# A change to a kernel

A Trainium2 kernel in raw Bass. Each change is traced through the code before it is run; then its result is given, and at the end why.

## The inputs

From the reference program:

~~~python
D_MODEL = 2048
BATCH = 1
SEQ = 256
DEPTH = 2
F32 = jnp.float32
ALPHA = (2.0 * DEPTH) ** 0.25
BETA = (8.0 * DEPTH) ** -0.25
RWKV_HEAD_DIM = 64
RWKV_DIM = D_MODEL // 2
RWKV_HEADS = RWKV_DIM // RWKV_HEAD_DIM
DECAY_LORA = 96
ICL_LORA = 96
GATE_LORA = 256
W_DECAY_SCALE = 0.606531
RWKV_GN_EPS = 64e-5
RWKV_SHIFT_COLS = 3 * RWKV_DIM + DECAY_LORA + ICL_LORA + GATE_LORA
GLA_HEADS = 4
GLA_VDIM = D_MODEL // 2
GLA_KDIM = GLA_VDIM // 2
GLA_DK = GLA_KDIM // GLA_HEADS
GLA_DV = GLA_VDIM // GLA_HEADS
GLA_GATE_LORA = 16
GLA_GATE_NORMALIZER = 16.0
GLA_CHUNK = 64
AB_IN = RWKV_SHIFT_COLS + 2 * GLA_KDIM + GLA_VDIM + GLA_GATE_LORA + GLA_VDIM
AB_OUT = RWKV_DIM + GLA_VDIM
DIFF_HEAD_DIM = 64
DIFF_V_DIM = 2 * DIFF_HEAD_DIM
DIFF_HEADS = D_MODEL // DIFF_V_DIM
DIFF_Q_DIM = DIFF_HEADS * 2 * DIFF_HEAD_DIM
DIFF_VDIM_TOT = DIFF_HEADS * DIFF_V_DIM
Q_BLOCK = 128
ROPE_THETA = 10000.0
D_FF = -(-(8 * D_MODEL) // (3 * 256)) * 256
N_EVEN = (DEPTH + 1) // 2
~~~

The reference program's inputs, by name, type and shape:

~~~text
x: float32 [1, 256, 2048]
c: float32 [1, 2048]
ada_w: float32 [2, 2, 2048, 6144]
ada_b: float32 [2, 2, 6144]
ln_g: float32 [2, 2, 2048]
ln_b: float32 [2, 2, 2048]
ffn_w_in: float32 [2, 2048, 11264]
ffn_w_out: float32 [2, 5632, 2048]
ab_w_in: float32 [1, 2048, 6608]
ab_w_out: float32 [1, 2048, 2048]
rwkv_mu: float32 [1, 3520]
rwkv_w0: float32 [1, 2, 1024]
rwkv_w_up: float32 [1, 2, 96, 1024]
rwkv_a0: float32 [1, 1024]
rwkv_a_up: float32 [1, 96, 1024]
rwkv_g_up: float32 [1, 256, 1024]
rwkv_k_k: float32 [1, 1024]
rwkv_k_a: float32 [1, 1024]
rwkv_r_k: float32 [1, 16, 64]
rwkv_gn_g: float32 [1, 1024]
rwkv_gn_b: float32 [1, 1024]
gla_gate_up: float32 [1, 2, 16, 512]
gla_gate_b: float32 [1, 2, 512]
gla_norm_g: float32 [1, 256]
diff_w_in: float32 [1, 2048, 6144]
diff_w_out: float32 [1, 2048, 2048]
diff_lambda: float32 [1, 4, 64]
diff_subln_g: float32 [1, 128]
~~~

## The kernel

This version passes the check below. Parts that the changes do not touch are left out, as marked.

~~~python
from contextlib import ExitStack
import numpy as np
import concourse.bass as bass
from concourse import mybir
ALU = mybir.AluOpType
ACT = mybir.ActivationFunctionType
F32 = mybir.dt.float32
F32R = mybir.dt.float32r
AX_X = mybir.AxisListType.X
P = 128
D = 2048
SEQ = 256
# ... lines 13 to 20 left out
PAIRS = RW // P
# ... lines 22 to 38 left out
NCH = SEQ // CH
NU = 2 * NCH
LEVELS = 6
# ... lines 42 to 53 left out
C_ID, C_ONES, C_HEADS, C_SCORE, C_GLA, C_LEVEL, C_RESET, C_COS, C_SIN = (
    0, 128, 256, 384, 640, 896, 896 + 2 * LEVELS * CH, 896 + 2 * LEVELS * CH + SEQ, 896 + 2 * LEVELS * CH + SEQ + 64)
C_I2 = C_SIN + 64
C_N = C_I2 + CH
def constants():
# ... lines 59 to 69 left out
    for d in range(2):
        for lv in range(LEVELS):
            b = 1 << lv
            row, col = (p % CH)[:, None], np.arange(CH)[None, :]
            if d != (lv > 0):
                row, col = CH - 1 - row, CH - 1 - col
            m = (row // (2 * b) == col // (2 * b)) & (row // b % 2 == 0) & (col // b % 2 == 1)
            at = C_LEVEL + (d * LEVELS + lv) * CH
# ... lines 78 to 86 left out
def build_trunk(nc, x_in, c_in, ada_w, ada_b, ln_g, ln_b, ffn_w_in, ffn_w_out, ab_w_in, ab_w_out,
# ... lines 88 to 90 left out
    with ExitStack() as ctx:
        def sb(name, shape, dt=F32, stack=ctx):
            return stack.enter_context(nc.sbuf_tensor("s_" + name, shape, dt))
        def sem(name):
            return ctx.enter_context(nc.semaphore(name))
# ... lines 96 to 152 left out
        R_GB = sb("R_GB", [P, 2, NU, P], stack=r2)
        R_AT = sb("R_AT", [P, 2, NU, 2, CH], stack=r2)
        R_VV = sb("R_VV", [P, 2, NCH, CH], stack=r2)
        R_C0 = sb("R_C0", [P, NU, CH], stack=r2)
        R_W = sb("R_W", [P, NU, CH], stack=r2)
        R_V = sb("R_V", [P, NU, CH], stack=r2)
        R_Q = sb("R_Q", [P, NU, CH], stack=r2)
        R_WF = sb("R_WF", [P, NU, CH], stack=r2)
        R_U = sb("R_U", [P, NU, CH], stack=r2)
# ... lines 162 to 201 left out
        R_KR = rawf[:, 0:3 * NU * P].rearrange("p (b u n) -> p b u n", b=3, n=P)
        R_GA = rawf[:, 3 * NU * P:6 * NU * P].rearrange("p (b u n) -> p b u n", b=3, n=P)
        R_up = rawf[:, 6 * NU * P:6 * NU * P + 5 * P].rearrange("p (a n) -> p a n", n=P)
        R_lora = rawf[:, 6 * NU * P + 5 * P:6 * NU * P + 5 * P + 4 * SEQ].rearrange("p (j t) -> p j t", t=SEQ)
# ... lines 206 to 210 left out
        pa = ctx.enter_context(nc.psum_tensor("pa", [P, 2, W], F32))
        pb = ctx.enter_context(nc.psum_tensor("pb", [P, 2, W], F32))
        py = ctx.enter_context(nc.psum_tensor("py", [P, 2, W], F32))
        pt = ctx.enter_context(nc.psum_tensor("pt", [P, 2, W], F32))
        L1, L2, L3 = py[:, 0], pt[:, 0], pa[:, 0]
        C1, C2 = pb[:, 0], pb[:, 1]
        P1, P2, P3 = py[:, 1], pt[:, 1], pa[:, 1]
        G_gate, G_qk = (P2, P1, P3, P2), (L2, L1, L2, P2)
# ... lines 219 to 224 left out
        level_masks = cst[:, C_LEVEL:C_LEVEL + 2 * LEVELS * CH].rearrange("p (d l n) -> p d l n", d=2, l=LEVELS)
        eye2 = cst[:, C_I2:C_I2 + CH]
        def level_mask(lv):
            return level_masks[:, :, lv].unsqueeze(2).to_broadcast((P, 2, NCH, CH))
# ... lines 229 to 232 left out
        def flat(tile):
            return tile[:].rearrange("p u n -> p (u n)")
# ... lines 235 to 265 left out
        lora_turned = sem("lora_turned")
        lora_padded = sem("lora_padded")
        lora_mixed = sem("lora_mixed")
        lora_ready = sem("lora_ready")
        bd_zero = sem("bd_zero")
        passed = sem("passed")
        up_in = sem("up_in")
        rk_turned = sem("rk_turned")
        zf_ready = sem("zf_ready")
        rkv_mixed = sem("rkv_mixed")
        v_turned = sem("v_turned")
        uv_ready = sem("uv_ready")
        sq_ready = sem("sq_ready")
        ss_done = sem("ss_done")
        ss_clamped = sem("ss_clamped")
        rn_ready = sem("rn_ready")
        q_ready = sem("q_ready")
        bonus_done = sem("bonus_done")
        up_done = sem("up_done")
        up_act = sem("up_act")
        logs_ready = sem("logs_ready")
        exps_ready = sem("exps_ready")
        ab_ready = sem("ab_ready")
        scores_done = sem("scores_done")
        g_ready = sem("g_ready")
        ab_turned = sem("ab_turned")
        abt_ready = sem("abt_ready")
        q_done = sem("q_done")
        qc_ready = sem("qc_ready")
        first_ready = sem("first_ready")
        bonus_out = sem("bonus_out")
# ... lines 297 to 303 stand in the diff
        ybd_ready = sem("ybd_ready")
        yt_done = sem("yt_done")
        gg_turned = sem("gg_turned")
        gg_ready = sem("gg_ready")
        og_ready = sem("og_ready")
        gla_in = sem("gla_in")
        head_done = sem("head_done")
        g_logit = sem("g_logit")
        g_turned = sem("g_turned")
        g_qk = sem("g_qk")
        g_gate = sem("g_gate")
        g_x = sem("g_x")
        g_soft = sem("g_soft")
        g_logs = sem("g_logs")
        g_exps = sem("g_exps")
        g_prod = sem("g_prod")
        g_att = sem("g_att")
        g_kdt_done = sem("g_kdt_done")
        g_kdt = sem("g_kdt")
        g_attm = sem("g_attm")
        g_kv = sem("g_kv")
        g_states = sem("g_states")
        g_o = sem("g_o")
        g_sq = sem("g_sq")
        g_var = sem("g_var")
        g_rstd = sem("g_rstd")
        g_on = sem("g_on")
        g_oT = sem("g_oT")
        split_hi = sem("split_hi")
        split_lo = sem("split_lo")
        ln_in = sem("ln_in")
# ... lines 335 to 392 left out
        def high(act, c, s, width=W):
            act.wait_ge(raw_in[s], c * 16 + (16 * len(JOBS) + 16))
            act.wait_ge(unit_done, c * 4 + s + 1)
            act.activation(wh[:, s % 2, :, 0:width], raw[:, s, :, 0:width], ACT.Copy).then_inc(hi_done, 1)
# ... lines 397 to 434 left out
        def part_cols(pe, g, bank=None):
# ... lines 436 to 442 left out
        def part_store(dve, g, bank=None):
# ... lines 444 to 462 left out
        def cond_store(dve, j, bank=None):
# ... lines 464 to 468 left out
        def multiply(pe, c, s, lhs, bank, width=W, start=True, stop=True, tile0=None, k0=None,
                     free=None):
# ... lines 471 to 486 left out
        def project(pe, c, n, lhs, done, free, bank, width=W, call=None, between=None, ready=None):
# ... lines 488 to 517 left out
        def turn_act(act, call, c, groups=range(0, 8)):
            shift = small[:, 16:32] if call else ada[:, 0, 0:16]
            for g in groups:
# ... lines 521 to 531 left out
                act.activation(hth[:, k - 1], htmp[:, g % 2, 0], ACT.Copy).then_inc(h_hi, 1)
# ... lines 533 to 597 left out
        def split_act(act, call):
            for g in range(KT // 2):
                act.activation(hth[:, 2 * g:2 * g + 2], xf[:, 2 * g:2 * g + 2], ACT.Copy).then_inc(split_hi, 1)
# ... lines 601 to 605 left out
        def gate_pe(pe, n, g, bank, late=False):
# ... lines 607 to 617 left out
        def gate_act(act, n, g, bank):
            act.wait_ge(gate_mm, n * 4 + g + 1)
            act.activation(gate_bc[:, g * W:(g + 1) * W], bank, ACT.Copy, bias=1.0).then_inc(gate_out, 1)
# ... lines 621 to 681 left out
        def out_act(act, c0, n0, n, ahead=0):
            end_load(act, n)
            for q in range(4):
                for s in range(4):
                    if q or s >= ahead:
                        high(act, c0 + q, s)
                    if q and s == 0:
                        act.wait_ge(pa_done, n0 + q)
                        act.activation(ysum[:, 0, (q - 1) * W:q * W], pa[:, 0], ACT.Copy).then_inc(pa_free, 1)
                        act.wait_ge(unit_done, (c0 + q) * 4 + 2)
                        act.activation(ysum[:, 1, (q - 1) * W:q * W], pa[:, 1], ACT.Copy).then_inc(pa_free, 1)
# ... lines 693 to 742 left out
        def in_act(act, c0, dest):
            with act.Fori(0, 11) as t:
                high(act, t + c0 + 1, 0)
                act.wait_ge(pa_done, t + c0 + 1 - PA_SKIP[c0])
                act.activation(dest[:, 0, bass.ds(t * W, W)], pa[:, 0], ACT.Copy).then_inc(pa_free, 1)
                act.wait_ge(unit_done, t * 4 + 4 * c0 + 6)
                act.wait_ge(x_scaled, 2)
                act.activation(dest[:, 1, bass.ds(t * W, W)], pa[:, 1], ACT.Copy).then_inc(pa_free, 1)
# ... lines 751 to 755 left out
            act.activation(dest[:, 0, 11 * W:12 * W], pa[:, 0], ACT.Copy).then_inc(pa_free, 1)
            act.wait_ge(unit_done, 4 * (c0 + 11) + 6)
            act.activation(dest[:, 1, 11 * W:12 * W], pa[:, 1], ACT.Copy).then_inc(pa_free, 1)
# ... lines 759 to 780 left out
        def ffn_act(act, c0, f, n_pa, n):
# ... lines 782 to 794 left out
            def turned(g):
                act.wait_ge(gu_turned, g + 1)
                act.activation(guh[:, 0:2].rearrange("p k t -> p (k t)"), pt[:, 0], ACT.Copy)
                act.activation(guh[:, 2:4].rearrange("p k t -> p (k t)"), pb[:, 0], ACT.Copy).then_inc(guh_ready, 1)
# ... lines 799 to 1056 left out
        def _(act):
            act.wait_ge(tab_turned, 1)
            act.activation(tab[:], pa[:, 0, 0:T_N], ACT.Copy).then_inc(tab_copied, 1)
# ... lines 1060 to 1066 left out
            for c in range(ABC):
# ... lines 1068 to 1071 left out
                act.activation(z[:, 0, cols], pa[:, 0, 0:width_of(c)], ACT.Copy).then_inc(front_free, 1)
                act.wait_ge(unit_done, 2 * c + 4)
                act.activation(z[:, 1, cols], pa[:, 1, 0:width_of(c)], ACT.Copy).then_inc(front_free, 1)
# ... lines 1075 to 1081 left out
            act.activation(R_pad[0:LORA, 0:2, 1:1 + SEQ], py[0:LORA, 0].rearrange("p (j t) -> p j t", t=SEQ), ACT.Copy)
            act.activation(R_pad[:, 2:4, 1:1 + SEQ], py[:, 1].rearrange("p (j t) -> p j t", t=SEQ),
                           ACT.Copy).then_inc(lora_padded, 1)
# ... lines 1085 to 1095 left out
            def z_copy(m):
# ... lines 1097 to 1099 left out
                act.activation(R_zf[:, 0:2, 1:1 + SEQ], P1.rearrange("p (j t) -> p j t", t=SEQ), ACT.Copy)
                act.activation(R_zf[:, 2, 1:1 + SEQ], P2[:, 0:SEQ], ACT.Copy)
# ... lines 1102 to 1114 left out
            def rates(n):
# ... lines 1116 to 1121 left out
                act.activation(R_g[:, n % 4], P1[:, SEQ:W], ACT.Copy).then_inc(up_act, 1)
            def square(n):
                act.wait_ge(rkv_mixed, n + 1)
                if n:
                    act.wait_ge(ss_done, n)
                act.activation(R_sq[:], R_rk[:, 1], ACT.Square, scale=neg[:, n:n + 1]).then_inc(sq_ready, 1)
            def norm_ln(n):
                act.wait_ge(ss_clamped, n + 1)
                act.activation(R_rn[:], R_rn[:], ACT.Ln)
                act.drain()
            def norm_exp(n):
                act.activation(R_rn[:], R_rn[:], ACT.Exp, scale=-0.5).then_inc(rn_ready, 1)
            def exps(n):
                act.wait_ge(logs_ready, n + 1)
                if n:
                    act.wait_ge(ab_ready, n)
                if n > 2:
                    act.wait_ge(s_ready, 3 * (n - 2))
                act.activation(e1_at, R_cs[:].rearrange("p d (c n) -> p d c n", n=CH), ACT.Exp, scale=-DECAY)
                act.activation(R_e2[:], R_cs[:], ACT.Exp, scale=DECAY)
                act.drain()
                act.activation(R_dec[:, n % 3, :, 0], e1_at[:, 0, :, CH - 1], ACT.Copy)
                act.activation(R_dec[:, n % 3, ::-1, 1], e1_at[:, 1, :, 0], ACT.Copy).then_inc(exps_ready, 1)
            def turned_ab(t, part):
                act.wait_ge(ab_turned, 2 * t + part + 1)
                bank = (P2, P3)[part]
                act.activation(R_AT[:, t % 2, part * NCH:(part + 1) * NCH].rearrange("p u s n -> p (u s n)"), bank,
                               ACT.Copy).then_inc(abt_ready, 1)
            def turned_v(t):
                act.wait_ge(v_turned, t + 1)
                act.activation(R_VV[:, t % 2].rearrange("p c n -> p (c n)"), P1[:, 0:SEQ], ACT.Copy).then_inc(uv_ready, 1)
# ... lines 1153 to 1161 stand in the diff
            def chain_u(c, i):
                act.wait_ge(u_done, 4 * c + i + 1)
                act.activation(R_U[:, i:NU - i:NU - 1 - 2 * i], C1[:, 2 * CH:4 * CH].rearrange("p (d n) -> p d n", n=CH),
                               ACT.Copy, scale=-1.0).then_inc(u_ready, 1)
            def output(c):
                act.wait_ge(y_done, c + 1)
                if c:
                    act.wait_ge(ybd_ready, c)
                act.activation(flat(R_y), C1[:, SEQ:W], ACT.Copy).then_inc(y_ready, 1)
            def gla_gate_act():
                act.wait_ge(gg_turned, 1)
                act.activation(L_gg[0:GLORA], P1[0:GLORA, 0:SEQ], ACT.Copy).then_inc(gg_ready, 1)
            def gla_exp(pair):
                act.wait_ge(g_x, pair + 1)
                b = L_b[:, 2 * pair:2 * pair + 2]
                act.activation(b, b, ACT.Exp, scale=-1.0)
            def gla_ln(pair):
                b = L_b[:, 2 * pair:2 * pair + 2]
                act.activation(b, b, ACT.Ln, bias=1.0).then_inc(g_soft, 1)
            def gla_qk(h):
                act.wait_ge(g_turned, h + 1)
                if h == 0:
                    act.wait_ge(ab_ready, PAIRS)
                act.activation(L_qk[:, h].rearrange("p j t -> p (j t)"), G_qk[h], ACT.Copy).then_inc(g_qk, 1)
            def gla_exps(h):
                act.wait_ge(g_logs, h // 2 + 1)
                act.wait_ge(g_logit, GH)
                act.activation(L_e1[:, h], L_b[:, h], ACT.Exp)
                for d in range(2):
                    for c in range(NCH):
                        end = c * CH + (CH - 1 if d == 0 else 0)
# ... lines 1193 to 1196 left out
            def gla_kdt(h):
                act.wait_ge(g_kdt_done, h + 1)
                act.activation(L_kdt[:, h % 2].rearrange("p d i n -> p (d i n)"), G_kdt, ACT.Copy).then_inc(g_kdt, 1)
# ... lines 1200 to 1208 left out
                act.wait_ge(g_oT, h + 1)
                for j in range(2):
                    ins = act.activation(xf[:, 8 + 2 * h + j], G_turn[:, j * SEQ:(j + 1) * SEQ], ACT.Identity,
                                         scale=tab[:, T_NG + j:T_NG + j + 1])
                ins.then_inc(head_done, 1)
            def split_high(g):
                if g >= 4:
                    act.wait_ge(head_done, g - 3)
                elif g == 0:
                    act.wait_ge(tail_done, PAIRS)
                act.activation(hth[:, 2 * g:2 * g + 2], xf[:, 2 * g:2 * g + 2], ACT.Copy).then_inc(split_hi, 1)
            def out_gate(i):
                act.activation(z[:, i, Z_OG:Z], z[:, i, Z_OG:Z], ACT.Silu).then_inc(og_ready, 1)
            load_up(0)
            for t in range(-2, PAIRS + 1):
                c, n, m = t - 1, t + 1, t + 2
                lev, chain, front = 0 <= t < PAIRS, 0 <= c < PAIRS, 0 <= n < PAIRS
                if chain:
                    chain_x(c, 0)
                if t == PAIRS - 1:
                    gla_gate_act()
                if lev:
                    level_v(t, 1)
                if t == PAIRS:
                    gla_qk(2)
                if chain:
                    chain_u(c, 0)
                if t == PAIRS:
                    gla_qk(3)
                    gla_exps(0)
                if front:
# ... lines 1240 to 1247 stand in the diff
                    square(n)
                if chain:
                    chain_x(c, 1)
                if lev:
                    level_v(t, 2)
                if chain:
                    chain_u(c, 1)
                if t == PAIRS - 1:
# ... lines 1256 to 1263 stand in the diff
                    chain_x(c, 2)
                if lev:
                    level_v(t, 3)
                if t == PAIRS:
                    gla_kdt(0)
                if chain:
# ... lines 1270 to 1277 stand in the diff
                if front:
                    exps(n)
                if chain:
                    chain_x(c, 3)
                if lev and t < PAIRS - 1:
                    turned_ab(t, 0)
                if lev:
                    level_v(t, 4)
                if t == PAIRS - 1:
                    act.drain()
                    gla_ln(0)
                if chain:
                    chain_u(c, 3)
# ... lines 1291 to 1297 stand in the diff
                    turned_v(t)
# ... lines 1299 to 1305 stand in the diff
                    gla_qk(1)
                if t == PAIRS:
                    gla_exps(2)
                if chain:
                    output(c)
                if t == PAIRS:
                    gla_exps(3)
                if m < PAIRS:
                    z_copy(m)
                if front:
                    level_v(n, 0)
                if m < PAIRS:
                    z_own(m)
                    decays(m)
            for h in range(GH):
                gla_squares(h)
                if h + 1 < GH:
                    gla_kdt(h + 1)
                if h:
                    gla_head(h - 1)
                if h and h < GH - 1:
                    split_high(2 * h - 2)
                    split_high(2 * h - 1)
                if h == GH - 2:
                    split_high(4)
                    act.wait_ge(g_prod, GH)
                    high(act, 13, 0)
            split_high(5)
            split_high(6)
            high(act, 13, 1)
            gla_head(GH - 1)
# ... lines 1337 to 1350 left out
            def turned_qk(h):
# ... lines 1352 to 1354 left out
                act.activation(A_qkT[:, h % 2].rearrange("p j t -> p (j t)"), pt[:, 0], ACT.Copy).then_inc(at_T, 1)
# ... lines 1356 to 1366 left out
            def turned_p(h):
# ... lines 1368 to 1370 left out
                act.activation(A_pT[:].rearrange("p k t -> p (k t)"), pt[:, 1], ACT.Copy).then_inc(at_pT, 1)
# ... lines 1372 to 1377 left out
            def split_high(m):
                act.wait_ge(at_scaled, 2 * m + 2)
                act.activation(hth[:, 2 * m:2 * m + 2], A_t2[:, m % 2], ACT.Copy).then_inc(at_hi, 1)
# ... lines 1381 to 1399 left out
        def _(dve):
# ... lines 1401 to 1489 left out
                dve.scalar_tensor_tensor(R_kk[:], R_rk[:, 1], neg[:, n:n + 1], R_rn[:], ALU.mult, ALU.mult)
                if n:
                    dve.wait_ge(bonus_done, n)
                dve.scalar_tensor_tensor(R_rkr[:], R_rk[:, 0], tab[:, T_RK + n:T_RK + n + 1], R_ks[:], ALU.mult, ALU.mult)
                dve.drain()
                dve.tensor_tensor(R_qa[:], R_kk[:], R_lw[:, 2], ALU.mult).then_inc(q_ready, 1)
            def factors(n):
                dve.wait_ge(exps_ready, n + 1)
                if n > 2:
                    dve.wait_ge(y_done, n - 2)
                kr = R_KR[:, n % 3].rearrange("p (d c) n -> p d c n", d=2)
                ab = R_AB[n % 2].rearrange("p (d c) s n -> p d c s n", d=2)
                e2 = R_e2[:].rearrange("p d (c n) -> p d c n", n=CH)
                dve.tensor_tensor(kr[:, :, :, 0:CH], both(R_kk[:]), e1_before, ALU.mult)
                dve.tensor_tensor(kr[:, :, :, CH:P], both(R_rk[:, 0]), e1_at, ALU.mult)
                if n > 1:
                    dve.wait_ge(ab_turned, 2 * n - 2)
                dve.tensor_tensor(ab[:, :, :, 1], both(R_ks[:]), e2, ALU.mult)
                dve.drain()
                dve.tensor_tensor(ab[:, :, :, 0], both(R_qa[:]), e2, ALU.mult).then_inc(ab_ready, 1)
            def masked(p, part):
                d = part % 2
                mask = cst[:, C_SCORE + d * P:C_SCORE + (d + 1) * P].unsqueeze(1).to_broadcast((P, NCH, P))
                bank = (P2, P3, P2, P1)[part]
                to = R_GA[:, p % 3] if part < 2 else R_GB[:, p % 2]
                dve.wait_ge(scores_done, 4 * p + part + 1)
                dve.tensor_tensor(to[:, d * NCH:(d + 1) * NCH], bank.rearrange("p (c n) -> p c n", n=P), mask,
                                  ALU.mult).then_inc(g_ready, 1)
            def first(n):
                dve.drain()
                dve.tensor_tensor(R_C0[:].rearrange("p (d c) n -> p d c n", d=2),
# ... lines 1521 to 1532 stand in the diff
                fresh = C2[:, 0:2 * CH].rearrange("p (d n) -> p d n", n=CH)
                if i:
                    dve.tensor_tensor(R_S[:, i], R_S[:, i - 1], fresh, ALU.add)
                    dve.drain()
                    fresh = R_S[:, i]
                dve.tensor_tensor(R_S[:, i], fresh, dec, ALU.mult).then_inc(s_ready, 1)
            def bonus(n):
                dve.wait_ge(bonus_done, n + 1)
                dve.tensor_tensor(R_bonus[:, n % 3], C2[:, SEQ:W], R_v[:, n % 2], ALU.mult).then_inc(bonus_out, 1)
            def moments(c):
                dve.wait_ge(y_ready, c + 1)
                for k in range(NCH):
                    dve.bn_stats(R_st[:, k], R_y[:, k])
                dve.drain()
                for k in range(NCH):
                    dve.bn_aggr(R_mv[:, k], R_st[:, k])
                dve.drain()
                dve.tensor_scalar(small[:, 16:20], R_mv[:, :, 1], GN_EPS, None, ALU.add).then_inc(ys_var, 1)
            def normed(c):
                dve.wait_ge(ys_rstd, c + 1)
                for k in range(NCH):
                    ins = dve.tensor_scalar(R_yn[:, k], R_y[:, k], R_mv[:, k, 0:1], small[:, 24 + k:25 + k],
                                            ALU.subtract, ALU.mult)
                ins.then_inc(ybd_ready, 1)
            def finish(c):
                dve.wait_ge(yt_done, c + 1)
                dve.scalar_tensor_tensor(R_bonus[:, c % 3], (C2 if c == PAIRS - 1 else P3)[:, SEQ:W], tab[:, T_GNG + c:T_GNG + c + 1], R_bonus[:, c % 3],
                                         ALU.mult, ALU.add)
                dve.drain()
                dve.scalar_tensor_tensor(xf[:, c], R_bonus[:, c % 3], tab[:, T_GNB + c:T_GNB + c + 1], R_g[:, c % 4],
# ... lines 1563 to 1620 left out
                        dve.drain()
                dve.drain().then_inc(g_states, 1)
            def gated(h):
                dve.wait_ge(g_rstd, h + 1)
                if h == 0:
                    dve.wait_ge(og_ready, 2)
                for i in range(NT):
                    at = Z_OG + h * DV
                    ins = dve.scalar_tensor_tensor(L_o[:, h % 2, i], G_out[h % 2][:, i * DV:(i + 1) * DV], small[:, 32 + i:33 + i],
                                                   z[:, i, at:at + DV], ALU.mult, ALU.mult)
                ins.then_inc(g_on, 1)
            def split_low(g):
                dve.wait_ge(split_hi, g + 1)
                dve.tensor_tensor(htl[:, 2 * g:2 * g + 2], xf[:, 2 * g:2 * g + 2],
                                  hth[:, 2 * g:2 * g + 2].bitcast(F32), ALU.subtract).then_inc(split_lo, 1)
            for t in range(-2, PAIRS + 2):
                c, n, p = t - 1, t + 1, t - 2
                lev, chain, front, tail = 0 <= t < PAIRS, 0 <= c < PAIRS, 0 <= n < PAIRS, 0 <= p < PAIRS
                gla = t == PAIRS - 1
                if t > PAIRS:
                    break
                if lev:
                    level_q(t, 1)
                if gla:
                    normed(p)
                    logits(0)
                if front:
                    shifts(n)
                    mix(n)
                if chain:
                    state(c, 0)
# ... lines 1652 to 1657 stand in the diff
                    logits(2)
                    logits(3)
                    state(c, 1)
                if front:
                    sums(n)
                    clamp(n)
                if tail:
                    finish(p)
                if lev and not gla:
                    masked(t, 2)
                if t == PAIRS:
                    prods(0)
# ... lines 1670 to 1675 stand in the diff
                    masked(t, 2)
                if lev:
                    masked(t, 3)
                if front:
                    keys(n)
# ... lines 1681 to 1686 stand in the diff
                if front:
# ... lines 1688 to 1693 stand in the diff
                    masked(n, 1)
                    first(n)
                if lev and not gla:
                    cond_step(dve, 32 + 2 * t)
                if gla:
                    logs(0)
                    logs(1)
                if front:
                    bonus(n)
                if t == PAIRS:
                    attended(0)
                    prods(1)
                    states(0)
                if chain:
                    moments(c)
                if lev and not gla:
                    cond_step(dve, 33 + 2 * t)
            for h in range(GH):
                if h:
                    states(h)
                if h == 1:
                    finish(PAIRS - 1)
                if h == GH - 1:
                    low(dve, 13, 0)
                if h + 1 < GH:
                    attended(h + 1)
                if h == 0:
                    normed(PAIRS - 1)
                if h + 2 < GH:
                    prods(h + 2)
                if h == GH - 2:
# ... lines 1725 to 1830 left out
        def _(pe):
# ... lines 1832 to 1872 left out
            def two(out_, lhs, rhs, start=False):
                for r in (slice(0, CH), slice(CH, P)):
                    mm = pe.matmul(out_[r], lhs[r], rhs[r], start=start, stop=True, skip_group_check=True)
                return mm
            def unit(bank, u, width=CH):
                return bank[:, u * width:(u + 1) * width]
# ... lines 1879 to 1903 left out
            def head_sums(n, c):
# ... lines 1905 to 1909 left out
                if c >= 0:
# ... lines 1911 to 1917 left out
                    for k in range(NCH):
                        mm = two(bank[:, SEQ + k * CH:SEQ + (k + 1) * CH], R_yn[:, k], eye2, start=(k == 0))
# ... lines 1920 to 1923 left out
            def scores(p, part):
# ... lines 1925 to 1935 left out
                else:
                    pe.wait_ge(up_act, min(2 * p + 4, 2 * PAIRS))
                    if p:
                        pe.wait_ge(uv_ready, p)
                d = part % 2
                bank = (P2, P3, P2, P1)[part]
                for k in range(NCH):
                    u = d * NCH + k
                    mm = two(unit(bank, k, P), R_AB[p % 2][:, u, part // 2], R_KR[:, p % 3, u], start=(k == 0))
                mm.then_inc(scores_done, 1)
            def turn_ab(t, part):
                pe.wait_ge(g_ready, 4 * t + 3)
                if part:
                    if t + 1 < PAIRS:
                        pe.wait_ge(ss_clamped, t + 2)
                    if t > 1:
                        pe.wait_ge(tail_done, t - 1)
                bank = (P2, P3)[part]
                for k in range(NCH):
                    for a in range(2):
                        mm = two(unit(bank, 2 * k + a), R_AB[t % 2][:, part * NCH + k, a], eye2, start=(k == 0 and a == 0))
                mm.then_inc(ab_turned, 1)
            def turn_v(t):
                pe.wait_ge(g_ready, 4 * t + 4)
                for k in range(NCH):
                    mm = two(unit(P1, k), R_v[:, t % 2, k * CH:(k + 1) * CH], eye2, start=(k == 0))
                mm.then_inc(v_turned, 1)
            def first(n):
                pe.wait_ge(first_ready, n + 1)
                if n:
                    pe.wait_ge(vc_ready, 5 * n)
# ... lines 1967 to 1976 stand in the diff
                    mm = two(unit(L1, u), R_GA[:, t % 3, u, 0:CH], R_V[:, u], start=(u == 0))
                mm.then_inc(q_done, 1)
# ... lines 1979 to 1992 stand in the diff
            def chunks(i):
                return (0, i, i), (1, NCH - 1 - i, 2 * NCH - 1 - i)
            def chain_x(c, i):
                if i == 0:
                    pe.wait_ge(uv_ready, c + 1)
                    pe.wait_ge(g_ready, 4 * c + 4)
                    if c:
                        pe.wait_ge(y_ready, c)
                for d, k, u in chunks(i):
                    mm = two(unit(C1, d), R_GB[:, c % 2, u, 0:CH], R_VV[:, c % 2, k], start=(d == 0))
                if i:
                    pe.wait_ge(s_ready, 3 * c + i)
                    for d, k, u in chunks(i):
                        mm = two(unit(C1, d), R_KR[:, c % 3, u, 0:CH], R_S[:, i - 1, d])
# ... lines 2007 to 2013 stand in the diff
                mm.then_inc(u_done, 1)
            def chain_s(c, i):
                if i == 0:
                    pe.wait_ge(abt_ready, 2 * c + 2)
                    pe.wait_ge(bonus_out, min(c + 2, PAIRS))
                pe.wait_ge(u_ready, 4 * c + i + 1)
                for d, k, u in chunks(i):
                    two(unit(C2, d), R_AT[:, c % 2, u, 1], R_VV[:, c % 2, k], start=(d == 0))
                    mm = two(unit(C2, d), R_AT[:, c % 2, u, 0], R_U[:, u])
                mm.then_inc(s_done, 1)
            def outputs(c):
                pe.wait_ge(u_ready, 4 * c + 4)
                for i in range(NCH):
                    for d, k, u in chunks(i):
                        o = unit(C1, NCH + k)
                        two(o, R_GB[:, c % 2, u, CH:P], R_VV[:, c % 2, k], start=(i == 0 and d == 0))
                        mm = two(o, R_GA[:, c % 3, u, CH:P], R_U[:, u])
                        if i:
                            mm = two(o, R_KR[:, c % 3, u, CH:P], R_S[:, i - 1, d])
                mm.then_inc(y_done, 1)
            def bonus(n):
                pe.wait_ge(q_ready, n + 1)
                if n > 1:
                    pe.wait_ge(s_ready, 3 * (n - 1))
                pe.matmul(C2[:, SEQ:W], heads1, R_rkr[:], start=True, stop=True).then_inc(bonus_done, 1)
            def gla_low():
                pe.wait_ge(uv_ready, PAIRS - 1)
                for i in range(NT):
                    mm = pe.transpose(P1[0:GLORA, i * P:(i + 1) * P], z[:, i, Z_GG:Z_OG], ident)
                mm.then_inc(gg_turned, 1)
            def gla_gate(h):
# ... lines 2045 to 2052 left out
                for d in range(2):
                    mm = pe.matmul(G_gate[h][:, d * SEQ:(d + 1) * SEQ], L_up[0:GLORA, d, h * DK:(h + 1) * DK],
                                   L_gg[0:GLORA], start=True, stop=True)
                mm.then_inc(g_gate, 1)
            def gla_turn(h):
                if h == 0:
                    pe.wait_ge(vc_ready, 5 * PAIRS)
                elif h == 1:
                    pe.wait_ge(qc_ready, 5 * PAIRS)
                elif h == 2:
                    pe.wait_ge(g_qk, 1)
                else:
                    pe.wait_ge(abt_ready, 2 * PAIRS - 1)
                for j in range(2):
                    for i in range(NT):
                        at = Z_Q + (j * GH + h) * DK
                        mm = pe.transpose(G_qk[h][:, j * SEQ + i * P:j * SEQ + (i + 1) * P], z[:, i, at:at + DK], ident)
                mm.then_inc(g_turned, 1)
            def gla_scores(h):
                pe.wait_ge(g_prod, h + 1)
                if h:
                    pe.wait_ge(g_attm, h)
                else:
                    pe.wait_ge(g_qk, 2)
                for d in range(2):
                    for i in range(NT):
                        ts_ = slice(i * P, (i + 1) * P)
                        mm = pe.matmul(G_att[:, (d * NT + i) * P:(d * NT + i + 1) * P], L_kb[:, h % 2, d, ts_],
                                       L_qb[:, h % 2, d, ts_], start=True, stop=True)
                mm.then_inc(g_att, 1)
            def gla_turn_k(h):
# ... lines 2084 to 2090 stand in the diff
                                          L_kd[:, h % 2, d, i * P:(i + 1) * P], ident)
                mm.then_inc(g_kdt_done, 1)
            def gla_kv(h):
                if h == 0:
                    pe.wait_ge(g_qk, GH)
                    pe.wait_ge(tail_done, PAIRS - 1)
                pe.wait_ge(g_kdt, h + 1)
                for (d, c), bank in G_kv.items():
                    r = slice(c % 2 * CH, c % 2 * CH + CH)
                    at = Z_V + h * DV
                    mm = pe.matmul(bank, L_kdt[r, h % 2, d, c // 2], z[r, c // 2, at:at + DV], start=True, stop=True)
                mm.then_inc(g_kv, 1)
            def gla_inner(h):
                pe.wait_ge(g_attm, h + 1)
                if h == 0:
                    pe.wait_ge(uv_ready, PAIRS)
                elif h == 1:
                    pe.wait_ge(y_ready, PAIRS)
                else:
                    pe.wait_ge(g_on, h - 1)
                at = Z_V + h * DV
                for i in range(NT):
                    for d in range(2):
                        pe.matmul(G_out[h % 2][:, i * DV:(i + 1) * DV], L_att[:, h % 2, d, i], z[:, i, at:at + DV],
                                  start=(i == 0 and d == 0), stop=True, skip_group_check=True)
            def gla_cross(h):
                pe.wait_ge(g_states, h + 1)
                for d in range(2):
                    for i in range(1, NCH):
                        c = i if d == 0 else NCH - 1 - i
                        mm = pe.matmul(G_out[h % 2][c % 2 * CH:c % 2 * CH + CH, c // 2 * DV:c // 2 * DV + DV],
                                       L_qb[:, h % 2, d, c * CH:(c + 1) * CH], L_S[:, d, i - 1], start=False, stop=True,
                                       skip_group_check=True)
                mm.then_inc(g_o, 1)
            def gla_turn_out(h):
                pe.wait_ge(g_on, h + 1)
                if h == 0:
                    pe.wait_ge(tail_done, PAIRS)
                else:
                    pe.wait_ge(head_done, h)
                for j in range(2):
                    for i in range(NT):
                        mm = pe.transpose(G_turn[:, j * SEQ + i * P:j * SEQ + (i + 1) * P],
                                          L_o[:, h % 2, i, j * P:(j + 1) * P], ident)
                mm.then_inc(g_oT, 1)
            for t in range(-2, PAIRS + 1):
                gla = t == PAIRS - 1
                c, n, m = t - 1, t + 1, t + 2
                lev, chain, front = 0 <= t < PAIRS, 0 <= c < PAIRS, 0 <= n < PAIRS
                if lev:
                    level_q(t, 1)
                if chain:
                    chain_x(c, 0)
                if gla:
                    gla_low()
                if t == PAIRS:
                    gla_turn(2)
                if front:
                    up_rates(n)
                if lev:
                    level_v(t, 1)
                if chain:
# ... lines 2153 to 2160 stand in the diff
                    gla_gate(2)
                if chain:
                    chain_s(c, 0)
                if lev and not gla:
                    scores(t, 2)
                if lev:
                    level_q(t, 2)
                if chain:
                    chain_x(c, 1)
                if n >= 0 and not gla:
                    head_sums(n, t - 2)
                if lev:
# ... lines 2173 to 2180 stand in the diff
                    head_sums(n, t - 2)
                if chain:
                    chain_s(c, 1)
                if lev and not gla:
                    scores(t, 3)
                if lev:
                    level_q(t, 3)
                if chain:
                    chain_x(c, 2)
                if t == PAIRS:
                    gla_scores(0)
                    gla_turn_k(0)
                if lev and not gla:
                    turn_ab(t, 0)
                if lev:
# ... lines 2196 to 2203 stand in the diff
                    scores(t, 3)
                if chain:
                    chain_s(c, 2)
                if lev and not gla:
                    turn_ab(t, 1)
                if lev:
                    level_q(t, 4)
                if chain:
                    chain_x(c, 3)
                if lev and not gla:
                    turn_v(t)
                if lev:
                    level_v(t, 4)
                if t == PAIRS:
                    gla_kv(0)
                if chain:
# ... lines 2220 to 2227 stand in the diff
                    turn_ab(t, 1)
                if lev:
                    level_q(t, 5)
                if front:
# ... lines 2232 to 2238 stand in the diff
                if chain:
                    outputs(c)
                if front:
                    bonus(n)
                if m < PAIRS:
                    z_turn(m)
                    up_decays(m)
                if front:
                    first(n)
            for h in range(GH):
                if h:
                    gla_inner(h)
                if h + 1 < GH:
                    gla_scores(h + 1)
                gla_cross(h)
                if h + 1 < GH:
                    gla_turn_k(h + 1)
                if h:
                    gla_turn_out(h - 1)
                if h + 1 < GH:
                    gla_kv(h + 1)
                if h == 0:
                    head_sums(PAIRS + 2, PAIRS - 1)
            pe.wait_ge(tail_done, PAIRS)
            out_pe(pe, 13, 13, 0, ready=split_lo, last=lambda: gla_turn_out(GH - 1))
            part_cols(pe, 2)
            pe.sem_inc(pb_free, 2)
            pe.sem_inc(py_free, 2)
            ffn_pe(pe, C_FFN0, 0, 0, 1, 48)
            turn_project(pe, 2, C_DIFF, 17 + FG)
            with pe.Fori(1, 6) as t:
# ... lines 2270 to 2351 left out
~~~

## The check

Each version is built for the chip and then run in the instruction-level simulator with its race detector on. The run must end, and the outputs must be finite and agree with the reference within bounds. A version can fail by a data race, a semaphore race, a deadlock, NaN or inf, wrong values, a read of memory that it has not written, or a refusal by the build. The simulator fills memory that was never written with NaN and refuses most reads of bytes that still belong to an earlier tile. The race detector takes semaphore waits and drains, with what follows from them, as order. Queue order serves between TensorE's matmuls and transposes, except in the row-tile case below; on another engine it does not order a compute instruction's write after an earlier compute instruction's read, whatever the distance. It also counts as data races, when nothing orders them, two engines on one PSUM bank and 32-partition quadrant, reads included; two matmuls from different row tiles of one tiling mode into one bank and quadrant; and two Pool instructions in which different Q7 cores both read or both write the same 16 partitions, the cores being counted from each operand's start partition. A wait on an engine's compute instruction covers its earlier compute instructions. Most reads of SBUF or PSUM bytes last written under another tensor's name are refused, padding included.

## Change 1, to the kernel above

~~~diff
--- before.py
+++ after.py
@@ -297,7 +297,9 @@
         vc_ready = sem("vc_ready")
         v_done = sem("v_done")
         w_done = sem("w_done")
-        wc_ready = sem("wc_ready")
+        wt_ready = sem("wt_ready")
+        ws_ready = sem("ws_ready")
+        wf_ready = sem("wf_ready")
         tail_done = sem("tail_done")
         ys_var = sem("ys_var")
         ys_rstd = sem("ys_rstd")
@@ -1153,9 +1155,12 @@
             def level_v(t, lv):
                 act.wait_ge(v_done, 5 * t + lv + 1)
                 act.activation(flat(R_V), L2, ACT.Copy).then_inc(vc_ready, 1)
-            def level_w(t, lv):
-                act.wait_ge(w_done, 5 * t + lv)
-                act.activation(flat(R_WF if lv == LEVELS - 1 else R_W), L3, ACT.Copy).then_inc(wc_ready, 1)
+            def last_seed(t):
+                act.wait_ge(wt_ready, 4 * t + 4)
+                act.activation(L3, flat(R_W), ACT.Copy).then_inc(ws_ready, 1)
+            def last_w(t):
+                act.wait_ge(w_done, t + 1)
+                act.activation(flat(R_WF), L3, ACT.Copy).then_inc(wf_ready, 1)
             def chain_x(c, i):
                 act.wait_ge(x_done, 4 * c + i + 1)
                 act.activation(flat(R_X), C1[:, 0:2 * CH], ACT.Copy).then_inc(xs_ready, 1)
@@ -1240,8 +1245,6 @@
                     rates(n)
                     if m < PAIRS:
                         load_up(m)
-                if lev:
-                    level_w(t, 1)
                 if t == PAIRS - 1:
                     out_gate(0)
                 if front:
@@ -1256,8 +1259,6 @@
                     out_gate(1)
                 if t == PAIRS:
                     gla_exps(1)
-                if lev:
-                    level_w(t, 2)
                 if front:
                     norm_ln(n)
                 if chain:
@@ -1270,8 +1271,6 @@
                     chain_u(c, 2)
                 if front:
                     norm_exp(n)
-                if lev:
-                    level_w(t, 3)
                 if t == PAIRS - 1:
                     gla_exp(0)
                     gla_exp(1)
@@ -1291,7 +1290,7 @@
                 if lev and t < PAIRS - 1:
                     turned_ab(t, 1)
                 if lev:
-                    level_w(t, 4)
+                    last_seed(t)
                 if t == PAIRS - 1:
                     turned_ab(t, 0)
                 if lev:
@@ -1299,7 +1298,7 @@
                 if t == PAIRS - 1:
                     turned_ab(t, 1)
                 if lev:
-                    level_w(t, 5)
+                    last_w(t)
                 if t == PAIRS - 1:
                     gla_ln(1)
                     gla_qk(0)
@@ -1521,12 +1520,15 @@
                                   R_GA[:, n % 3, :, 0:CH].rearrange("p (d c) n -> p d c n", d=2), level_mask(0), ALU.mult)
                 dve.drain()
                 if n:
-                    dve.wait_ge(w_done, 5 * n)
+                    dve.wait_ge(w_done, n)
                 dve.tensor_tensor(R_W[:], R_C0[:], eye2.unsqueeze(1).to_broadcast((P, NU, CH)), ALU.add).then_inc(first_ready, 1)
             def level_q(t, lv):
                 dve.wait_ge(q_done, 5 * t + lv)
                 dve.tensor_tensor(R_Q[:].rearrange("p (d c) n -> p d c n", d=2), by_chunk(L1), level_mask(lv),
                                   ALU.mult).then_inc(qc_ready, 1)
+            def level_t(t, lv):
+                dve.wait_ge(v_done, 5 * t + lv + 1)
+                dve.transpose(flat(R_W), L2).then_inc(wt_ready, 1)
             def state(c, i):
                 dec = R_dec[:, c % 3, i].unsqueeze(2).to_broadcast((P, 2, CH))
                 dve.wait_ge(s_done, 3 * c + i + 1)
@@ -1652,6 +1654,7 @@
                 if tail and not gla:
                     normed(p)
                 if lev:
+                    level_t(t, 1)
                     level_q(t, 2)
                 if gla:
                     logits(1)
@@ -1670,6 +1673,7 @@
                 if chain and not gla:
                     state(c, 1)
                 if lev:
+                    level_t(t, 2)
                     level_q(t, 3)
                 if gla:
                     cond_step(dve, 32 + 2 * t)
@@ -1681,6 +1685,7 @@
                 if chain:
                     state(c, 2)
                 if lev:
+                    level_t(t, 3)
                     level_q(t, 4)
                 if gla:
                     cond_step(dve, 33 + 2 * t)
@@ -1688,6 +1693,7 @@
                     unit_keys(n)
                     factors(n)
                 if lev:
+                    level_t(t, 4)
                     level_q(t, 5)
                 if front:
                     masked(n, 0)
@@ -1967,10 +1973,6 @@
                 for u in range(NU):
                     mm = two(unit(L2, u), R_W[:, u], eye2, start=(u == 0))
                 mm.then_inc(v_done, 1)
-                if n:
-                    pe.wait_ge(wc_ready, 5 * n)
-                for u in range(NU):
-                    two(unit(L3, u), eye2, R_W[:, u], start=(u == 0))
             def level_q(t, lv):
                 pe.wait_ge(vc_ready, 5 * t + lv)
                 for u in range(NU):
@@ -1979,14 +1981,13 @@
             def level_v(t, lv):
                 pe.wait_ge(qc_ready, 5 * t + lv)
                 if lv > 1:
-                    pe.wait_ge(wc_ready, 5 * t + lv - 1)
+                    pe.wait_ge(wt_ready, 4 * t + lv - 1)
                 for u in range(NU):
                     mm = two(unit(L2, u), R_W[:, u], R_Q[:, u])
                 mm.then_inc(v_done, 1)
-            def level_w(t, lv):
-                pe.wait_ge(qc_ready, 5 * t + lv)
-                if lv > 1:
-                    pe.wait_ge(wc_ready, 5 * t + lv - 1)
+            def last_w(t):
+                pe.wait_ge(qc_ready, 5 * t + 5)
+                pe.wait_ge(ws_ready, t + 1)
                 for u in range(NU):
                     mm = two(unit(L3, u), R_Q[:, u], R_W[:, u])
                 mm.then_inc(w_done, 1)
@@ -2007,7 +2008,7 @@
                 mm.then_inc(x_done, 1)
             def chain_u(c, i):
                 if i == 0:
-                    pe.wait_ge(wc_ready, 5 * c + 5)
+                    pe.wait_ge(wf_ready, c + 1)
                 pe.wait_ge(xs_ready, 4 * c + i + 1)
                 for d, k, u in chunks(i):
                     mm = two(unit(C1, 2 + d), R_WF[:, u], R_X[:, d], start=(d == 0))
@@ -2084,7 +2085,7 @@
                 if h:
                     pe.wait_ge(g_states, h)
                 else:
-                    pe.wait_ge(wc_ready, 5 * PAIRS)
+                    pe.wait_ge(wf_ready, PAIRS)
                 for d in range(2):
                     for i in range(NT):
                         mm = pe.transpose(G_kdt[:, (d * NT + i) * P:(d * NT + i + 1) * P],
@@ -2153,8 +2154,6 @@
                     chain_u(c, 0)
                 if t == PAIRS:
                     gla_turn(3)
-                if lev:
-                    level_w(t, 1)
                 if gla:
                     gla_gate(0)
                     gla_gate(1)
@@ -2173,8 +2172,6 @@
                     level_v(t, 2)
                 if chain:
                     chain_u(c, 1)
-                if lev:
-                    level_w(t, 2)
                 if gla:
                     gla_gate(3)
                     pe.wait_ge(g_logit, 3)
@@ -2196,8 +2193,6 @@
                     level_v(t, 3)
                 if chain:
                     chain_u(c, 2)
-                if lev:
-                    level_w(t, 3)
                 if gla:
                     pe.wait_ge(g_logit, GH)
                     scores(t, 2)
@@ -2220,8 +2215,6 @@
                     chain_u(c, 3)
                 if t == PAIRS:
                     gla_inner(0)
-                if lev:
-                    level_w(t, 4)
                 if gla:
                     turn_ab(t, 0)
                     turn_v(t)
@@ -2232,7 +2225,7 @@
                     scores(n, 0)
                     scores(n, 1)
                 if lev:
-                    level_w(t, 5)
+                    last_w(t)
                 if gla:
                     gla_turn(0)
                     gla_turn(1)
~~~

### Trace

1. The hunks, in order.
- Semaphores: `wc_ready` goes; `wt_ready`, `ws_ready`, `wf_ready` come.
- ACT functions: `level_w` goes. `last_seed` copies R_W into L3 and `last_w` copies L3 into R_WF.
- ACT loop: calls for levels 1 to 3 are removed, level 4 becomes `last_seed(t)`, level 5 becomes `last_w(t)`.
- DVE `first`: waits `w_done` >= n. New `level_t(t, lv)` transposes L2 into R_W, called for lv 1 to 4 before `level_q(t, lv+1)`.
- PE `first`: the matmuls that put R_W into L3 and their `wc_ready` wait go.
- PE `level_v`: waits `wt_ready` 4t+lv-1. `level_w` becomes `last_w`, called once per pair.
- `chain_u` waits `wf_ready` c+1; `gla_turn_k` waits `wf_ready` PAIRS. PE calls for levels 1 to 4 go.
- Banks: L2 = `pt[:, 0]`, L3 = `pa[:, 0]`.

2. Sizes. LEVELS is 6 and SEQ is 256. The masks use b up to 32, so CH is 64, NCH 4, NU 8. L2 is 512 fp32 columns, one bank, and `flat(R_W)` is [128, 512].

3. Does a DVE transpose give the right values? The Trainium skill (VectorE: DVE Perf Modes) says it works on 32×32 blocks only. After level lv a unit's matrix is block diagonal with blocks of 2^(lv+1): 4, 8, 16, 32 for lv 1 to 4. Off-diagonal 32×32 blocks are zero, so transposing each block in place equals the 64×64 transpose. Level 5, the one that crosses 32, stays on PE. The values hold. The operands are fp32, PSUM in and SBUF out, which VectorE may access; no printed line shows a refusal.

4. Counts. `v_done` rises once in `first` and once for each of lv 1 to 4, so 5t+lv+1 names level lv. `wt_ready` rises 4 per pair: level lv+1 of `level_v` needs 4t+lv, and `last_seed` needs 4t+4. `w_done`, `ws_ready` and `wf_ready` each rise once per pair. For t = 0 and t = 7 these give 4 and 32 for `wt_ready`, consistent with the waits.

5. R_W overwrites. `level_t(t, lv)` waits for the matmul that read R_W. `first(n)` on DVE waits `w_done` >= n, which follows `last_w(n-1)` on PE; that waited `ws_ready`, so the ACT read of R_W is over too. Both readers are covered.

6. L3 on ACT. Queue order does not put the seed's write after the earlier ACT read in `last_w(t-1)`. But `chain_u(t-1, 0)` on PE waits `wf_ready` >= t. It is issued before PE `level_v(t, 4)`, whose `v_done` leads to `level_t(t, 4)`, then to `wt_ready` 4t+4, for which `last_seed(t)` waits. That path orders it for t >= 1. For t = 0 the earlier users of `pa[:, 0]` on PE are in omitted lines.

7. L2 has two readers now. ACT:
`act.wait_ge(v_done, 5 * t + lv + 1)` then `act.activation(flat(R_V), L2, ACT.Copy).then_inc(vc_ready, 1)`.
DVE:
`dve.wait_ge(v_done, 5 * t + lv + 1)` then `dve.transpose(flat(R_W), L2).then_inc(wt_ready, 1)`.
Both wait for the same increment and both read all 128 partitions of one bank. Does anything else order them?

8. Level 1, t >= 1. Before `level_t(t, 1)` DVE runs `state(c, 0)`, which waits `s_done`. PE `chain_s(c, 0)` waits `u_ready` 4c+1, which ACT raises in `chain_u(c, 0)`, after its `level_v(t, 1)`. So the ACT read comes first. Levels 2 and 3 with a chain have the same shape: `state(c, 1)` and `state(c, 2)` stand before their transposes, and ACT's `chain_u(c, 1)` and `chain_u(c, 2)` stand after the matching reads. Those are closed.

9. Level 4. DVE runs `state(c, 2)`, `level_t(t, 3)`, `level_q(t, 4)`, then for a front `unit_keys(n)` and `factors(n)`, then `level_t(t, 4)`. `factors` waits `exps_ready`. On ACT, `exps(n)` is issued before `chain_x(c, 3)`, `turned_ab(t, 0)` and `level_v(t, 4)`, so that wait covers nothing as late as the L2 read. `state` exists for i 0 to 2 only. `level_q(t, 4)` waits `q_done` 5t+4, which rests on `vc_ready` 5t+4, the level 3 copy. At t = 1: PE finishes `level_v(1, 4)` and `v_done` becomes 10. ACT's copy and DVE's transpose are both released by 10. The next join is `q_done` 10, which needs `vc_ready` 10, and DVE waits for it in `level_q(1, 5)`, one call after the transpose.

10. Could the order run the other way, DVE before ACT? ACT `level_v(t, 4)` waits only `v_done`. `wt_ready` 4t+4 is first waited for by `last_seed(t)`, issued after that copy. Earlier ACT waits, such as `ab_turned` for `turned_ab(t, 0)`, are for PE work issued before `level_v(t, 4)` or for DVE work issued before `level_t(t, 4)`. Neither direction has a path, for any t.

11. t = 0 has no chain, so levels 2 and 3 lose the `state` link. `clamp(1)` waits on PE sums that follow ACT `square(1)`, issued before ACT `level_v(0, 2)`; nothing printed closes level 2 there either. Level 4 alone is enough.

12. Does read against read matter? The Trainium skill (PSUM — Partial Sum Buffer) records ScalarE-read with VectorE-read on one bank and quadrant as a `PSUM_COLLISION`, with mostly wrong data, and the check counts it.

13. The seed in L3. `last_w` issues `two(unit(L3, u), R_Q[:, u], R_W[:, u])` with start False on data written by ACT. By the same PSUM page, ACT writes do not set `has_written`. The start matmuls that set the bits for all 512 columns were removed, so the bits are whatever the front projection left. AB_IN is 6608, and 6608 - 12·512 = 464, so a last chunk in natural order would clear the bank and set only 464 columns. PE's front loop and any later use of `pa[:, 0]` are in omitted lines, so this stays a possible wrong-value fault.

14. Deadlock. `last_seed(t)` needs `level_t(t, 4)`, which needs PE `level_v(t, 4)` and ACT's earlier `exps`. `last_w` on PE needs `level_q(t, 5)` on DVE and `ws_ready`. `first(n)` on DVE comes after `level_q(t, 5)`. No cycle is seen. In the GLA tail, `gla_turn_k(0)` waits `wf_ready` PAIRS, raised in the pair before.

15. Weighing. The unordered ACT and DVE reads of L2 at level 4 lie on every pair and rest on printed lines. The bits under the seed rest on omitted lines and would show only in values, later. The forecast is a data race, as a PSUM bank conflict on `pt[:, 0]`, already in pair 0.

Verdict before the run: it fails with a data race (chance of passing: 5 in 100).

### Result

The version failed with a data race.

~~~text
PsumBankConflict: PSUM bank conflict (core 0): Activation READ(pt) and the earlier DVE READ(pt) both use PSUM bank 6, partitions 0-31, and nothing orders them: the earlier instruction is DVE instruction #260 and engine Activation is only synchronized with DVE instructions through #255.
Prior Instruction I-4129 : DVE StreamTranspose wait:S[v_done]>=2 out=[dt.float32@s_R_W_set:[[512, 128], [1, 512]]] in=[dt.float32@pt_set:[[1024, 128], [1, 512]]]  update:S[wt_ready]++1
Current Instruction I-1875 : ACT Activation wait:S[v_done]>=2 out=[dt.float32@s_R_V_set:[[512, 128], [1, 512]]] in=[dt.float32@pt_set:[[1024, 128], [1, 512]], 0, 1, 0] func=ActivationFunctionType.Copy  update:S[vc_ready]++1
~~~

## Trying a fix

Step 7 found this: DVE I-4129 (`level_t(0, 1)`) and ACT I-1875 (`level_v(0, 1)`) both wait `v_done` >= 2 and read bank 6. All four levels need `vc_ready` 5t+lv+1. Step 13's missing bits are likely next; one starting L3 group in PE `first(0)` sets them.

~~~diff
--- before.py
+++ after.py
@@ -1528,5 +1528,5 @@
                                   ALU.mult).then_inc(qc_ready, 1)
             def level_t(t, lv):
-                dve.wait_ge(v_done, 5 * t + lv + 1)
+                dve.wait_ge(vc_ready, 5 * t + lv + 1)
                 dve.transpose(flat(R_W), L2).then_inc(wt_ready, 1)
             def state(c, i):
@@ -1974,4 +1974,7 @@
                     mm = two(unit(L2, u), R_W[:, u], eye2, start=(u == 0))
                 mm.then_inc(v_done, 1)
+                if n == 0:
+                    for u in range(NU):
+                        two(unit(L3, u), eye2, R_W[:, u], start=(u == 0))
             def level_q(t, lv):
                 pe.wait_ge(vc_ready, 5 * t + lv)
~~~

The ACT copy now precedes each transpose, and its own wait carries `v_done`. `level_q(t, lv+1)` already needed the same `vc_ready` count one call later, so no cycle arises. PE `first(0)` sets all 512 columns' bits in L3; ACT replaces the data, and each `last_w` keeps the bits set. Left-out users of `pa[:, 0]`, the transpose's build rules and another bank pair remain as risks, so passing is likely but not sure. Chance of passing: 80 in 100.

The patched version passed the check.

The run confirms that copy before transpose orders the L2 reads; it was not on a chip. That hunk cures the race, giving up only the forbidden overlap. With a chain, `state` already orders levels 1 to 3, so there only level 4 needs the new wait. The L3 group takes back a little of the change and guesses at left-out lines. No message showed missing bits, so its need is unproven.

## Why change 1 failed

The deciding rule stands in the check, reads included, and in the Trainium skill (PSUM — Partial Sum Buffer): two engines may not use one bank and quadrant at once. Before the change, ACT alone read L2 in the level steps. A chip is exposed too: one increment releases both reads, and that page measures such overlap as error 1004 with mostly wrong data.

The trace in hindsight. Steps 7 and 12 decided it: two readers of `pt[:, 0]` released by one increment, and reads count. Step 11 is incomplete: it says "levels 2 and 3 lose the `state` link", but level 1 loses it too at t = 0, and that is the level reported. Step 15 therefore rests on the level 4 reads, which no message names, though it places the first conflict in pair 0 rightly. Step 10's "for any t" passes over the left-out body of `cond_step` in the last pair.

Step 13's doubt rested on left-out lines. The failing version stopped at the race, and the patched version starts a group in L3, so its pass does not show what bits the front projection left. The pass does support steps 3, 4 and 14 on values, counts and deadlock.

To carry over. When a change gives one PSUM bank and 32-partition quadrant a second reader on another engine, look for an order between the two reads themselves, since waiting for the same producer gives none. Test the first trip separately, where the blocks that happen to join the engines are skipped.
